# A change to a kernel

A Trainium2 kernel in Tile. Each change is traced through the code before it is run; then its result is given, and at the end why.

## The inputs

From the reference program:

~~~python
D_MODEL = 1024
BATCH = 1
SEQ = 256
DEPTH = 4
GRID_W = 64
CTX_LEN = 256
N_MIXERS = 4
BLOCK = 128
EPS = 1e-6
ROPE_BASE = 10000.0
ADALN_CHUNKS = 6
ATT_HEADS = 16
ATT_KV_HEADS = 4
ATT_GROUP = ATT_HEADS // ATT_KV_HEADS
ATT_HEAD_DIM = D_MODEL // ATT_HEADS
ATT_IN_DIM = (ATT_HEADS + 2 * ATT_KV_HEADS) * ATT_HEAD_DIM
WINDOW = 128
SSM_D_INNER = 2 * D_MODEL
SSM_HEAD_DIM = 64
SSM_HEADS = SSM_D_INNER // SSM_HEAD_DIM
SSM_GROUPS = 4
SSM_HPG = SSM_HEADS // SSM_GROUPS
SSM_STATE = 128
SSM_CONV = 5
SSM_CONV_DIM = SSM_D_INNER + 2 * SSM_GROUPS * SSM_STATE
SSM_IN_DIM = SSM_D_INNER + SSM_CONV_DIM + 2 * SSM_HEADS
ML_HEADS = 8
ML_QK_DIM = D_MODEL // (2 * ML_HEADS)
ML_V_DIM = D_MODEL // ML_HEADS
ML_IN_DIM = 2 * ML_HEADS * ML_QK_DIM + 2 * ML_HEADS * ML_V_DIM + 4 * ML_HEADS
MLA_HEADS = 16
MLA_Q_RANK = D_MODEL // 4
MLA_KV_RANK = D_MODEL // 4
MLA_NOPE = 64
MLA_ROPE = 32
MLA_V = 64
MLA_IN_DIM = MLA_Q_RANK + MLA_KV_RANK + MLA_ROPE
MOE_GROUPS = 4
~~~

The reference program's inputs, by name, type and shape:

~~~text
x: float32 [1, 256, 1024]
c: float32 [1, 1024]
ctx: float32 [1, 256, 1024]
c_ctx: float32 [1024]
norm1_g: float32 [4, 1024]
norm2_g: float32 [4, 1024]
w_mod: float32 [4, 1024, 6144]
b_mod: float32 [4, 6144]
moe_w_group: float32 [4, 1024, 4]
moe_b_group: float32 [4, 4]
moe_w_expert: float32 [4, 1024, 16]
moe_b_expert: float32 [4, 16]
moe_w_gate: float32 [4, 16, 1024, 256]
moe_w_up: float32 [4, 16, 1024, 256]
moe_w_down: float32 [4, 16, 256, 1024]
attn_w_in: float32 [1, 1024, 1536]
attn_sink: float32 [1, 16]
attn_w_out: float32 [1, 1024, 1024]
ssm_w_in: float32 [1, 1024, 5184]
ssm_conv_w: float32 [1, 5, 3072]
ssm_conv_b: float32 [1, 3072]
ssm_dt_bias: float32 [1, 2, 32]
ssm_a_log: float32 [1, 2, 32]
ssm_d: float32 [1, 2, 32]
ssm_norm_g: float32 [1, 2048]
ssm_w_out: float32 [1, 2048, 1024]
mlstm_w_in: float32 [1, 1024, 3104]
mlstm_gate_b: float32 [1, 4, 8]
mlstm_norm_g: float32 [1, 1024]
mlstm_w_out: float32 [1, 1024, 1024]
mla_w_in: float32 [1, 1024, 544]
mla_q_norm_g: float32 [1, 256]
mla_w_q_up: float32 [1, 256, 1536]
mla_kv_norm_g: float32 [1, 256]
mla_w_kv_up: float32 [1, 256, 2048]
mla_w_out: float32 [1, 1024, 1024]
final_norm_g: float32 [1024]
~~~

## The kernel

This version passes the check below. Parts that the changes do not touch are left out, as marked.

~~~python
from collections import deque
from contextlib import ExitStack
import concourse.bass as bass
import concourse.tile as tile
from concourse import mybir
F32 = mybir.dt.float32
F32R = mybir.dt.float32r
BF = mybir.dt.bfloat16
I32 = mybir.dt.int32
AF = mybir.ActivationFunctionType
OP = mybir.AluOpType
AX = mybir.AxisListType
PSUM = bass.MemoryType.PSUM
DRAM = bass.MemoryType.DRAM
D = 1024
# ... lines 16 to 18 left out
class Trunk:
# ... lines 20 to 25 left out
    def setup(self):
        ctx, tc, nc, o = self.ctx, self.tc, self.nc, self.o
        self.const = ctx.enter_context(tc.tile_pool(name="const", bufs=1))
        self.S = ctx.enter_context(tc.tile_pool(name="small", bufs=4))
        self.H = ctx.enter_context(tc.tile_pool(name="stream", bufs=1))
        self.P = ctx.enter_context(tc.tile_pool(name="psum", bufs=1, space=PSUM))
        self.DR = ctx.enter_context(tc.tile_pool(name="dram", bufs=1, space=DRAM))
        if o["manual"]:
            ctx.enter_context(tc.manual_schedule())
        I, K = self.I, self.K
# ... lines 36 to 47 left out
        nc.gpsimd.iota(ij, pattern=[[1, 128]], base=0, channel_multiplier=-1,
                       allow_small_or_imprecise_dtypes=True)
# ... lines 50 to 53 left out
        self.ident = mask(OP.is_equal, F32, "ident")
        self.identb = mask(OP.is_equal, BF, "identb")
        self.ge = mask(OP.is_ge, F32, "mge")
        self.le = mask(OP.is_le, F32, "mle")
# ... lines 58 to 65 left out
        nc.gpsimd.iota(self.slot, pattern=[[1, 128]], base=0, channel_multiplier=0,
                       allow_small_or_imprecise_dtypes=True)
        self.thr = self.const.tile([128, 4, 4], F32, name="thr")
        nc.gpsimd.iota(self.thr, pattern=[[-1, 4], [1, 4]], base=0, channel_multiplier=0,
                       allow_small_or_imprecise_dtypes=True)
        nc.vector.tensor_scalar(self.thr, self.thr, 0.0, TINY, op0=OP.is_ge, op1=OP.mult)
        self.tokv = self.const.tile([128, 4, 2, 2], BF, name="tokv")
        for c, pat, base, cm in ((0, [[0, 4], [0, 2]], 0, 1), (1, [[128, 4], [0, 2]], -4096, 0)):
# ... lines 74 to 76 left out
        nc.gpsimd.iota(self.unit, pattern=[[128, 16]], base=0, channel_multiplier=0,
                       allow_small_or_imprecise_dtypes=True)
        self.odd = self.const.tile([128, 8, 2], F32, name="odd")
        nc.gpsimd.iota(self.odd, pattern=[[0, 8], [64, 2]], base=0, channel_multiplier=0,
                       allow_small_or_imprecise_dtypes=True)
        self.rb = self.const.tile([128, 4, 20], F32, name="rb")
        st = self.const.tile([128, 128], F32, name="vrows", bufs=2)
# ... lines 84 to 92 left out
        ps = self.P.tile([128, 512], F32, name="tr", bufs=2)
# ... lines 94 to 100 left out
        T = lambda nm, shape: self.const.tile(shape, F32, name=nm)
# ... lines 102 to 123 left out
        p2 = self.tr()
# ... lines 125 to 137 left out
    def load_x(self):
        for t in range(4):
            src = self.I["ctx"] if t < 2 else self.I["x"]
# ... lines 141 to 151 left out
    def pool(self, name, side="left"):
        return self.tc.tile_pool(name=name, bufs=1, reuse_waits="tile", side=side)
    def acc(self):
        return self.P.tile([128, 512], F32, name="acc", bufs=3)
    def tr(self):
        return self.P.tile([128, 512], F32, name="tr", bufs=2)
# ... lines 158 to 170 left out
    def mod_round(self, i, r):
        nc, I = self.nc, self.I
        st = {}
        def step(j, load=None):
            if j == 0:
                st["ps"] = self.P.tile([128, 512], F32, name="wm", bufs=1)
            if j == 6:
                st["b"] = (self.const if r == 2 else self.lay).tile([128, 512], F32, name=f"mod{r}", bufs=1)
                (nc.vector if self.o["mv"] else nc.gpsimd).memset(st["b"], 0.0)
                for s in range(2):
                    b = I["b_mod"]
                    src = bass.AP(tensor=b.tensor, offset=b.offset + i * 6 * D + r * 2048,
                                  ap=[[512, 4], [1, 512]])
                    nc.scalar.dma_start(st["b"][s:128:32, :], src)
            src = I["w_mod"][i].rearrange("(p j) n -> p j n", j=8)[:, j, r * 2048:(r + 1) * 2048]
# ... lines 186 to 189 left out
        def fin():
            m = st["b"]
            nc.vector.tensor_add(m, st["ps"], m)
            if r == 0:
# ... lines 194 to 196 left out
                A = self.S.tile([128, 2, 8], F32, name="A1", bufs=2)
# ... lines 198 to 231 left out
    def fill(self, n=1):
# ... lines 233 to 253 left out
    def norm1_tiles(self, pool, hpool):
# ... lines 255 to 257 left out
        for t in range(4):
# ... lines 259 to 266 left out
            for h in range(2):
                ps = self.tr()
                for j in range(4):
                    c = (4 * h + j) * 128
                    tr = nc.tensor.transpose(ps[:, j * 128:(j + 1) * 128], xn[:, c:c + 128], self.ident)
                hf = pool.tile([128, 4, 128], F32, name="hf", bufs=2)
                for j in range(4):
                    a, b = self.A1[:, s, 4 * h + j:4 * h + j + 1], self.B1[:, s, 4 * h + j:4 * h + j + 1]
                    src = ps[:, j * 128:(j + 1) * 128]
# ... lines 276 to 306 left out
    def residual(self, pool, ps, t, c0, scale=None, last=False, bufs=2):
# ... lines 308 to 317 left out
    def out_proj(self, pool, w, lhs, tiles, k0=0, nk=8, scale=None, name="wo", bufs=None, kc=2, n=256, rb=1, gain=None):
        nc = self.nc
        for nb in range(0, D, n):
# ... lines 321 to 323 left out
            W = []
# ... lines 325 to 359 left out
    def route(self, pool, small, i, tiles, C, dense=False):
        nc, I, T = self.nc, self.I, len(tiles)
# ... lines 362 to 366 left out
        S = lambda nm, shape, dt=F32: small.tile([128, *shape], dt, name=nm)
        bias = self.rb[:, i, :]
        G, le = S("lg", [T, 4]), S("le4", [4 * T, 4])
# ... lines 370 to 373 left out
        for ti, t in enumerate(tiles):
# ... lines 375 to 377 left out
            hT.append(self.hT[ti] if ti < 2 else pool.tile([128, 8, 128], F32, name="h2T", bufs=T if dense else 2))
# ... lines 379 to 432 left out
        def weights():
            gm, den = S("gm", [T]), S("den", [T])
            nc.vector.tensor_reduce(gm, G, axis=AX.X, op=OP.max)
            ge = S("gexp", [T, 4])
# ... lines 437 to 555 left out
    def experts_dense(self, pool, i, tiles):
        nc, I = self.nc, self.I
        acc = [pool.tile([128, D], F32, name=f"dacc{ti}") for ti in range(len(tiles))]
        for e in range(16):
# ... lines 560 to 562 left out
            for ti in range(len(tiles)):
# ... lines 564 to 569 left out
                for nb in range(2):
                    py = self.acc()
# ... lines 572 to 604 left out
        pool, name, bufs = self.rings[-1 if self.ne >= 45 else self.ne % len(self.rings)]
# ... lines 606 to 619 left out
    def experts(self, pool, i, tiles, yd, release):
        nc, T = self.nc, len(tiles)
# ... lines 622 to 638 left out
        def fetch(e):
# ... lines 640 to 642 left out
            for h in range(2):
                ps = self.tr()
                for j in range(4):
                    nc.tensor.transpose(ps[:, j * 128:(j + 1) * 128], xg[:, 4 * h + j::8], self.ident)
# ... lines 647 to 663 left out
        def down(wd, a):
            aT = self.act_T(pool, a, True)
            py = [self.core() for _ in range(2)]
            for k in range(2):
                hi, lo = chunk(wd[:, k * D:(k + 1) * D].rearrange("p (b n) -> p b n", b=2))
                for nb in range(2):
                    self.mm3(py[nb], (aT[0][:, k, :], aT[1][:, k, :]), (hi[:, nb, :], lo[:, nb, :]), k == 0, k == 1)
            return py
        def rows(e, py):
            y = pool.tile([128, D], F32, name="y", bufs=self.o["yb"])
            w = self.sw[:, e:e + 1]
            nc.vector.tensor_scalar(y[:, :512], py[0], w, None, op0=OP.mult)
            nc.scalar.activation(y[:, 512:], py[1], AF.Copy, scale=w)
# ... lines 677 to 681 left out
        x, late, y = fetch(0), None, None
        for e in range(15):
# ... lines 684 to 688 left out
            if late:
                y = rows(e - 1, down(*late))
            x, late = nx, now
        po = release()
        sel = xgs[0][:, :512].rearrange("p (t k) -> p t k", t=4)
        pt = self.tr()
        for t in range(4):
            nc.vector.tensor_scalar(sel[:, t], self.slot, self.last[:, t:t + 1], None, op0=OP.is_equal)
            nc.tensor.transpose(pt[:, t * 128:(t + 1) * 128], sel[:, t], self.ident)
# ... lines 698 to 701 left out
        y = rows(14, down(*late))
        keep(14, y, nc.scalar)
        py = down(*gate_up(15, x))
        yh, yl = (po.tile([128, 2, 512], F32R, name="y" + k) for k in "hl")
        for nb in range(2):
            nc.scalar.activation(yh[:, nb], py[nb], AF.Copy, scale=sw)
            nc.vector.scalar_tensor_tensor(yl[:, nb], py[nb], sw, yh[:, nb], op0=OP.mult, op1=OP.subtract)
        return po, sT, yh, yl
    def experts_select(self, pool, i, tiles):
        nc, T = self.nc, len(tiles)
# ... lines 712 to 714 left out
        nc.scalar.activation(identr, self.ident, AF.Copy)
        def fetch(q):
# ... lines 717 to 724 left out
            for j in range(0, 8, 2):
                ps = self.tr()
                for jj in range(2):
                    for n, (t, k) in enumerate((t, k) for t in range(T) for k in range(2)):
# ... lines 729 to 736 left out
        def gate_up(u, x):
            w = [self.expert_weights(i, 2 * u + p) for p in range(2)]
            pg = self.acc()
            for j in range(8):
                for p, r in enumerate(halves):
# ... lines 742 to 744 left out
        def down(u, s, wd, a):
            aT = self.act_T(pool, a)
            ps = self.tr()
# ... lines 748 to 751 left out
            py = [self.core() for _ in range(2)]
            for nb in range(2):
                for k in range(2):
                    for p, r in enumerate(halves):
                        nc.tensor.matmul(py[nb][r, :], aT[:, k, r], wd[p][:, k * D + nb * 512:k * D + nb * 512 + 512],
                                         start=(k == 0), stop=(k == 1))
            w = sw[:, u:u + 1]
            for nb in range(2):
# ... lines 760 to 762 left out
                nc.vector.scalar_tensor_tensor(y, py[nb], w, g2[:, k], op0=OP.mult, op1=OP.mult)
                nc.scalar.activation(hi, y, AF.Copy)
                nc.vector.tensor_sub(lo, y, hi)
                for ti, t in enumerate(tiles):
# ... lines 767 to 770 left out
        xs = fetch(0)
        sw = slot_weights()
        g2 = self.mod_rows(pool, "g2", 2, 1)[1]
        late = None
        for u in range(8):
            if u % 2 and u < 7:
                xs += fetch((u + 1) // 2)
            x, s = xs[u]
            now = gate_up(u, x)
            if late:
                down(u - 1, *late)
            late = s, *now
        down(7, *late)
    def combine(self, pool, sT, yh, yl, yd, tiles):
# ... lines 785 to 787 left out
        for ti, k in self.o["go"]:
# ... lines 789 to 791 left out
            dst, add = ys[ti], dict(compute_op=OP.add) if k else {}
            if k and not ti and self.o["y0"]:
                dst, add = pool.tile([128, D], F32, name="y0"), {}
                first = dst
            last = nc.gpsimd.indirect_dma_start(
                out=dst, out_offset=None, in_=yd,
                in_offset=bass.IndirectOffsetOnAxis(ap=self.ri[:, 2 * ti + k:2 * ti + k + 1], axis=0),
                bounds_check=yd.shape[0] - 1, oob_is_err=True, **add)
        def add(t, after=None):
            x, y, c = self.X[t], ys[t], self.o["cadd"][t]
            for h in range(2):
# ... lines 803 to 807 left out
                if not t and first is not None:
                    nc.tensor.matmul(ps, self.ident, first[:, k], start=False, stop=False)
                nc.tensor.matmul(ps, self.ident, y[:, k], start=False, stop=True)
# ... lines 811 to 838 left out
    def attn_proj(self, pool, w_in, kz, vr, qT):
# ... lines 840 to 844 left out
        def rope(dst, src, t, nh):
            if t < 2:
                nc.scalar.activation(dst, src, AF.Copy)
                return
            c = cosd[:, t - 2, :].unsqueeze(1).to_broadcast([128, nh, 64])
            m = pool.tile([128, nh, 64], F32, name="ropetmp", bufs=2)
            nc.vector.tensor_mul(m, src, c)
            for h in range(2):
                sn = sind[:, t - 2, h * 32:(h + 1) * 32].unsqueeze(1).to_broadcast([128, nh, 32])
                nc.vector.tensor_mul(dst[:, :, h * 32:(h + 1) * 32], src[:, :, (1 - h) * 32:(2 - h) * 32], sn)
            nc.vector.tensor_add(dst, dst, m)
# ... lines 856 to 858 left out
        for nb, W in self.blocks(pool, w_in, D, 512):
            for t in range(4):
                ps = self.acc()
                self.rows_proj(ps[:, :256], W, t)
                tok = slice(t * 128, (t + 1) * 128)
# ... lines 864 to 868 left out
                p2 = self.tr()
                for a in range(2):
                    nc.tensor.transpose(p2[:, a * 128:(a + 1) * 128], kr[:, a * 128:(a + 1) * 128], self.ident)
                for v in range(4):
                    src = p2[halves[v % 2], v // 2 * 128:v // 2 * 128 + 128]
                    own = kz[v][0][halves[v % 2], tok]
                    nc.scalar.activation(own, src, AF.Copy)
                    nc.scalar.activation(kz[v][0][halves[1 - v % 2], tok], src, AF.Copy)
                    for r in halves:
                        nc.vector.tensor_sub(kz[v][1][r, tok], src, own)
        self.fill(self.o["fp"][0])
        for kv, W in self.blocks(pool, w_in, 0, D):
            if kv % 2 == 0:
                qrs = [pool.tile([128, 4, 2, 64], F32, name=f"qr{t}") for t in range(4)]
            for t in range(4):
                ps = self.acc()
                self.rows_proj(ps[:, :256], W, t)
# ... lines 886 to 888 left out
                tok = slice(t * 128, (t + 1) * 128)
                p2 = self.tr()
                for g in range(4):
                    nc.tensor.transpose(p2[:, g * 128:(g + 1) * 128],
                                        qrs[t][:, g].rearrange("p v d -> p (v d)"), self.ident)
                p3 = p2.rearrange("p (g k) -> p g k", g=4)
                for u, r in enumerate(halves):
                    d = qT[kv - 1 + u]
                    nc.scalar.activation(d[r, :, tok], p3[r], AF.Copy)
                    nc.vector.tensor_sub(d[halves[1 - u], :, tok], p3[r], d[r, :, tok])
            self.fill(self.o["fp"][1])
    def attn_core(self, pool, pout, kz, vr, qT):
        nc, I, o = self.nc, self.I, self.o
        sink = pool.tile([128, 16], F32, name="sink")
        nc.gpsimd.dma_start(sink, I["attn_sink"][0:1, :].to_broadcast([128, 16]))
# ... lines 904 to 906 left out
        for m, v in zip(mj, (self.le, self.ge)):
# ... lines 908 to 911 left out
        def probs(t, kv):
            nk = 2 if t < 2 else 4
            tok = slice(t * 128, (t + 1) * 128)
# ... lines 915 to 918 left out
            for g in range(4):
                hd = 4 * kv + g
                ps = self.acc()
                for n in range(2):
                    mark = [nc.tensor.matmul(ps[:, :nk * 128], qT[kv][:, g, tok], kz[kv][n][:, :nk * 128],
# ... lines 924 to 929 left out
                mark.append(nc.vector.tensor_reduce(mx, ps[:, :nk * 128], axis=AX.X, op=OP.max))
                nc.vector.tensor_scalar(nm[:, g:g + 1], mx, -0.125, nsink[:, hd:hd + 1], op0=OP.mult, op1=OP.min)
                p = pool.tile([128, 512], F32, name="p", bufs=o["pb"])
                nc.scalar.activation(p[:, :nk * 128], ps[:, :nk * 128], AF.Exp, bias=nm[:, g:g + 1], scale=0.125,
                                     accum_out=sm[:, g:g + 1])
                pr.append(p)
            nc.vector.tensor_add(es, nm, sink[:, 4 * kv:4 * kv + 4])
            nc.scalar.activation(es, es, AF.Exp)
            nc.vector.tensor_add(sm, sm, es)
            nc.vector.reciprocal(sm, sm)
            marks.append(mark)
            return pr, sm
        def values(t, kv, pr, sm):
            nk = 2 if t < 2 else 4
            tok = slice(t * 128, (t + 1) * 128)
            PT = [pool.tile([128, 2, 4, 128], F32, name="PT", bufs=o["ptb"]) for _ in range(nk // 2)]
            for g in range(4):
                p = pr[g][:, :nk * 128]
                (nc.gpsimd if g in o["pg"] else nc.vector).tensor_scalar(p, p, sm[:, g:g + 1], None, op0=OP.mult)
                p2 = self.tr()
                for k in range(nk):
                    nc.tensor.transpose(p2[:, k * 128:(k + 1) * 128], p[:, k * 128:(k + 1) * 128], self.ident)
# ... lines 952 to 963 left out
            hh, ll = ohi[kv][:, :, tok], olo[kv][:, :, tok]
            nc.scalar.activation(hh, pv, AF.Copy)
            nc.vector.tensor_sub(ll, pv, hh)
        late = None
        for t in range(4):
            for kv in range(4):
                now = t, kv, *probs(t, kv)
                if late:
                    values(*late)
                late = now
                with ExitStack() as behind:
                    for x in marks[-1 - o["fl"]]:
                        behind.enter_context(self.tc.issue_after(x.ins))
                    self.fill(int(o["fc"][4 * t + kv]))
        values(*late)
# ... lines 979 to 987 left out
    def split8(self, pool, tiles, cols, m, name, bufs):
        hi = pool.tile([128, 8, m], F32R, name=name + "_hi", bufs=bufs)
        lo = pool.tile([128, 8, m], F32R, name=name + "_lo", bufs=bufs)
        for q, v in enumerate(tiles):
# ... lines 992 to 995 left out
    def cols_proj(self, ps, W):
        for j in range(8):
            self.mm3(ps, (W[0][:, j, :], W[1][:, j, :]), self.h(j), j == 0, j == 7)
    def halves_proj(self, jobs):
        for c in (0, 256):
            for ps, W in jobs:
                for j in range(8):
                    self.mm3(ps[:, c:c + 256], W[j], self.h(j, c, c + 256), j == 0, j == 7)
    def log1p_exp_neg_abs(self, pool, x, name):
# ... lines 1005 to 1008 left out
        nc.scalar.activation(e, x, AF.Abs)
        nc.scalar.activation(e, e, AF.Exp, scale=-1.0)
        nc.vector.tensor_scalar(u, e, 1.0, None, op0=OP.add)
        nc.vector.scalar_tensor_tensor(e, u, -1.0, e, op0=OP.add, op1=OP.subtract)
        nc.scalar.activation(u, u, AF.Ln)
        nc.vector.tensor_sub(u, u, e)
        return u
    def ssm_gates(self, pool, keep, proj):
        nc, I = self.nc, self.I
        w_in = I["ssm_w_in"][0]
        tiles = [v[:, :, :64] for v in self.wcols(w_in, 5120, 64)]
        W = self.split8(pool, tiles, slice(0, 64), 64, "wdt", 1)
        ps = self.core()
        proj(ps[:64, :], [(W[0][:, j, :], W[1][:, j, :]) for j in range(8)])
        col = self.dtc
        x = pool.tile([64, 512], F32, name="dtx")
        nc.vector.tensor_scalar(x, ps[:64, :], col[:, 0:1], None, op0=OP.add)
        lg = self.log1p_exp_neg_abs(pool, x, ("dte", "dtu"))
        nc.vector.scalar_tensor_tensor(x, x, 0.0, lg, op0=OP.max, op1=OP.add)
# ... lines 1028 to 1036 stand in the diff
            nc.vector.tensor_copy(dst, p2[:, :256].rearrange("p (c h) -> p c h", c=4))
        p2 = self.core()
        for d, m in ((0, self.ge), (1, self.le)):
            nc.tensor.matmul(p2[:, d * 128:(d + 1) * 128], m, a_row[:, :, 32 * d:32 * d + 32], start=True, stop=True)
# ... lines 1041 to 1060 stand in the diff
        y = pool.tile([128, 512], F32, name="cy", bufs=2)
        w = lambda k: self.cw[:, 24 * k + f:24 * k + f + 1]
        if self.o["ac"]:
            nc.scalar.activation(y, ps, AF.Identity, scale=w(2), bias=w(5))
        else:
            nc.vector.tensor_scalar(y, ps, w(2), w(5), op0=OP.mult, op1=OP.add)
        yv, pv = (v.rearrange("p (s n) -> p s n", s=2) for v in (y, ps))
        for k in (0, 1, 3, 4):
            d = k - 2
            a, b = max(0, -d), 256 - max(0, d)
            last = nc.vector.scalar_tensor_tensor(yv[:, :, a:b], pv[:, :, a + d:b + d], w(k), yv[:, :, a:b],
                                                  op0=OP.mult, op1=OP.add)
        nc.scalar.activation(out, y, AF.Tanh)
        nc.vector.scalar_tensor_tensor(out, out, 1.0, y, op0=OP.add, op1=OP.mult)
        return last
    def wpair(self, c0, c1):
        w_in = self.I["ssm_w_in"][0]
        t = self.H.tile([128, 2048], F32, name="w", bufs=self.o["ring"]).rearrange("p (j n) -> p j n", n=128)
        for k, c in enumerate((c0, c1)):
            self.nc.sync.dma_start(t[:, 8 * k:8 * k + 8, :], w_in[:, c:c + 128].rearrange("(j p) n -> p j n", p=128))
        return t
    def cols128(self, pool, ps, t, k):
        for q in range(2):
            for j, w in enumerate(self.split128(pool, t, k, q)):
                self.mm3(ps, w, self.h(4 * q + j), q == 0 and j == 0, q == 1 and j == 3)
    def split128(self, pool, t, k, q, eng=None):
        hi, lo = (pool.tile([128, 4, 128], F32R, name="wc" + n, bufs=4) for n in "hl")
        v = t[:, 8 * k + 4 * q:8 * k + 4 * q + 4, :]
        self.nc.scalar.activation(hi, v, AF.Copy)
        (eng or self.nc.gpsimd).tensor_sub(lo, v, hi)
        return [(hi[:, j, :], lo[:, j, :]) for j in range(4)]
    def ssm_main(self, pool, late, mid, keep, heads):
        nc, o = self.nc, self.o
        T = lambda nm, bufs=1, p=pool: p.tile([128, 512], F32, name=nm, bufs=bufs)
        tok = lambda c: slice(c * 128, (c + 1) * 128)
        seg = lambda v: v.rearrange("p (c l) -> p c l", c=4)
        def bc(g, first=None, between=lambda ins: None):
            BT, CT, Br = T("xs", 3), T("CT", 2), T("Br", 2)
            CB = [T("CBf", 2), T("CBb", 2)]
            w = first or self.wpair(4096 + 128 * g, 4608 + 128 * g)
            for k, out in enumerate((BT, CT)):
                if first:
                    ps = w[k]
                else:
                    ps = self.acc()
                    self.cols128(mid, ps, w, k)
                between(self.conv_silu(pool, ps, 16 + 4 * k + g, out))
            p2 = self.tr()
            for c in range(4):
                nc.tensor.transpose(p2[:, tok(c)], BT[:, tok(c)], self.ident)
            nc.scalar.activation(Br, p2, AF.Copy)
            p2 = self.core()
            for c in range(4):
                nc.tensor.matmul(p2[:, tok(c)], BT[:, tok(c)], CT[:, tok(c)], start=True, stop=True)
            for d, m in ((0, self.ge), (1, self.le)):
                nc.vector.tensor_mul(seg(CB[d]), seg(p2), m.unsqueeze(1).to_broadcast([128, 4, 128]))
            return CT, Br, CB
        def px(ft):
            w = self.wpair(2048 + 128 * ft, 128 * ft)
            ps = self.acc()
            self.cols128(mid, ps, w, 0)
            xs = T("xs", 3)
            self.conv_silu(pool, ps, ft, xs)
            p2 = self.tr()
            for c in range(4):
                nc.tensor.transpose(p2[:, tok(c)], xs[:, tok(c)], self.ident)
            xr = T("xr", 2)
            nc.scalar.activation(xr, p2, AF.Copy)
            ps = self.acc()
            self.cols128(mid, ps, w, 1)
            zt = T("zt", 2, late)
            nc.scalar.activation(zt, ps, AF.Tanh, scale=0.5)
            nc.vector.scalar_tensor_tensor(zt, zt, 1.0, ps, op0=OP.add, op1=OP.mult)
# ... lines 1134 to 1175 stand in the diff
                    c = order[n]
                    nc.tensor.matmul(pq[:, tok(n)], Br[:, tok(c)], ud[d][:, tok(c)], start=True, stop=True)
                sv = late.tile([128, 3, 128], F32, name=f"st{d}")
                nc.scalar.activation(sv[:, 0, :], pq[:, :128], AF.Copy)
                for n in range(1, 3):
                    for h in range(2):
                        e = 32 * d + 2 * ft + h
                        k = slice(64 * h, 64 * h + 64)
# ... lines 1184 to 1200 stand in the diff
            else:
                nc.scalar.activation(zt, y, AF.Square)
                nc.gpsimd.tensor_add(gs, gs, zt)
            hi, lo = (late.tile([128, 512], F32R, name=f"y{k}{ft % 4}") for k in "hl")
            ng = self.ng[:, ft:ft + 1]
            nc.scalar.activation(hi, y, AF.Copy, scale=ng)
            nc.vector.scalar_tensor_tensor(lo, y, ng, hi, op0=OP.mult, op1=OP.subtract)
            return hi, lo
        def out(g, gs, ys):
            pn = self.core()
            for t in range(4):
                nc.tensor.matmul(pn[:, t:t + 1], gs[:, tok(t)], self.onesf[:, 0:1], start=True, stop=True)
            rs = mid.tile([128, 4], F32, name="grstd", bufs=2)
            nc.vector.tensor_scalar(rs, pn[:, 0:4], 1.0 / 512, EPS, op0=OP.mult, op1=OP.add)
            nc.gpsimd.tensor_tensor(rs, rs, self.mhalf.to_broadcast([128, 4]), op=OP.pow)
            self.out_proj(mid, self.I["ssm_w_out"][0], lambda k, t: (ys[k][0][:, tok(t)], ys[k][1][:, tok(t)]), range(4),
                          k0=4 * g, nk=4, scale=lambda t: rs[:, t:t + 1], name="wc", bufs=4, kc=1, n=512, rb=1)
        with self.pool("s_pre", "right") as pre:
            w = self.wpair(4096, 4608)
            first = [self.acc() for _ in range(2)]
            def proj(ps, W):
                self.halves_proj([(ps, W)] + [(first[k], [v for q in range(2) for v in self.split128(mid, w, k, q, nc.vector if o["fv"] else None)])
# ... lines 1223 to 1229 left out
        hpool = heads.enter_context(self.pool("s_head"))
        cur = px(0)
        done = None
        for g in range(4):
            for f in range(4):
                ft = 4 * g + f
                nxt = bc(g + 1) if f == 3 and g < 3 else None
                after = px(ft + 1) if ft < 15 else None
                if f == 0:
                    if done:
                        out(*done)
                    ys, gs = [], T("gsum", 1, late)
                ys.append(head(ft, *cur, *grp, gs, f == 0))
                cur, grp = after, nxt or grp
                self.fill(o["fs"][ft])
            done = g, gs, ys
        return lambda: out(*done)
    def mlstm(self):
        with ExitStack() as left, ExitStack() as right:
# ... lines 1249 to 1253 left out
            with self.pool("m_h") as ph:
# ... lines 1255 to 1260 left out
                with self.pool("m_proj") as pool, self.pool("m_kw") as pk:
                    st = self.mlstm_proj(pool, pk, pq, qT, kT, va, og, gt)
            with self.pool("m_core") as pool:
                self.mlstm_core(pool, pd, qT, kT, va, og, gt, st)
# ... lines 1265 to 1269 left out
    def mlstm_gates(self, pool, keep, gt):
# ... lines 1271 to 1276 left out
        for k in range(2):
# ... lines 1278 to 1284 left out
            jobs.append((self.core()[:64], [(hi[:, j, :], lo[:, j, :]) for j in range(8)]))
        self.halves_proj(jobs)
        for k in range(2):
            x = pool.tile([64, 512], F32, name=f"gx{k}")
            nc.vector.tensor_scalar(x, jobs[k][0], gb[:, k:k + 1], None, op0=OP.add)
            pg.append(x)
        ig, fg = pg
        lg = self.log1p_exp_neg_abs(pool, fg, ("ws", "wint"))
        nc.vector.scalar_tensor_tensor(fg, fg, 0.0, lg, op0=OP.min, op1=OP.subtract)
# ... lines 1294 to 1313 left out
        for d, order in ((0, (0, 1, 2, 3)), (1, (1, 0, 3, 2))):
            q = rows[d]
            for n, c in enumerate(order):
# ... lines 1317 to 1321 left out
                if n < 3:
                    nx = order[n + 1]
                    nc.vector.tensor_add(mp[q, nx:nx + 1], bc[q, last:last + 1], cm[q, last:last + 1])
        self.cmd = self.DR.tile([2, 4, 8, 128], F32, name="cmd")
# ... lines 1326 to 1330 left out
        for v, col in ((ws, cl), (wi, mp)):
            v3, c3 = v.rearrange("p (c n) -> p c n", c=4), col.unsqueeze(2).to_broadcast([64, 4, 128])
# ... lines 1333 to 1336 left out
            nc.scalar.activation(v, v, AF.Exp)
        em = bc
        nc.vector.tensor_add(em, bc, cm)
        nc.scalar.activation(em, em, AF.Exp, scale=-1.0)
        cw = pool.tile([64, 4], F32, name="cw")
        nc.vector.tensor_sub(cw, mp, cl)
        nc.scalar.activation(cw, cw, AF.Exp)
        cwd = self.DR.tile([64, 4], F32, name="cwd")
        nc.gpsimd.dma_start(cwd, cw)
        gt["cw"] = keep.tile([128, 2, 4, 4], F32, name="cwb")
        for h in range(2):
            for d in range(2):
                src = bass.AP(tensor=cwd.tensor, offset=cwd.offset + 128 * d + 4 * h, ap=[[0, 64], [8, 4], [1, 4]])
                nc.gpsimd.dma_start(gt["cw"][64 * h:64 * h + 64, d], src)
        for nm, v in (("r", r), ("ws", ws), ("wi", wi), ("em", em)):
            p2 = self.tr()
            for c in range(4):
                nc.tensor.transpose(p2[:, c * 64:(c + 1) * 64], v[:, c * 128:(c + 1) * 128], self.ident[:64, :64])
            gt[nm] = keep.tile([128, 4, 2, 8], F32, name="g_" + nm)
            nc.vector.tensor_copy(gt[nm], p2[:, :256].rearrange("p (c d h) -> p c d h", c=4, d=2)[:, :, :, :8])
    def mlstm_proj(self, pool, pk, keep, qT, kT, va, og, gt):
        nc, I = self.nc, self.I
        w_in = I["mlstm_w_in"][0]
        for c0, dst, sc in ((0, qT, 1.0), (512, kT, 0.125)):
            tiles = self.wcols(w_in, c0, 512)
            for a in range(4):
                W = self.split8(pool, tiles, slice(128 * a, 128 * a + 128), 128, "split", 3)
                ps = self.acc()
                self.cols_proj(ps, W)
                nc.scalar.activation(dst[a], ps, AF.Copy, scale=sc)
                self.fill(1)
        for t in range(4):
            nc.gpsimd.memset(va[t][:, :, 128:130], 1.0)
        for nb, W in self.blocks(pool, w_in, 1024, 1024):
            for t in range(4):
                ps = self.acc()
                self.rows_proj(ps[:, :256], W, t)
                nc.scalar.activation(va[t][:, 2 * nb:2 * nb + 2, :128], ps[:, :256].rearrange("p (h e) -> p h e", h=2),
                                     AF.Copy)
            self.fill(2)
        st = self.mlstm_states(pk, keep, kT, va, gt)
        for nb, W in self.blocks(pool, w_in, 2048, 1024):
            k = slice(256 * nb, 256 * nb + 256)
            for t in range(4):
                ps = self.acc()
                self.rows_proj(ps[:, :256], W, t)
                nc.scalar.activation(og[t][:, k], ps[:, :256], AF.Tanh, scale=0.5)
            self.fill(self.o["fm"][nb])
        return st
    def mlstm_states(self, pool, keep, kT, va, gt):
        nc = self.nc
        tok = lambda c: slice(c * 128, (c + 1) * 128)
        st = {}
        kw = {}
        for c in range(4):
            p2 = self.tr()
            for a in range(4):
                nc.tensor.transpose(p2[:, a * 128:(a + 1) * 128], kT[a][:, tok(c)], self.ident)
            for d in range(2):
# ... lines 1396 to 1398 left out
                nc.vector.tensor_mul(v.rearrange("p (h e) -> p h e", h=8), p2.rearrange("p (h e) -> p h e", h=8),
                                     gt["ws"][:, c, d, :].unsqueeze(2).to_broadcast([128, 8, 64]))
                kw[c, d] = v
        for d, order in ((0, (0, 1, 2, 3)), (1, (1, 0, 3, 2))):
            for n in range(3):
                c, nx = order[n], order[n + 1]
                s = keep.tile([128, 4, 130], F32, name=f"cst{d}{n}")
                for ab in range(2):
# ... lines 1407 to 1412 left out
                    for a in (2 * ab, 2 * ab + 1):
# ... lines 1414 to 1416 left out
                        else:
                            nc.vector.scalar_tensor_tensor(s[:, a, :], st[c, d][:, a, :], gt["cw"][:, d, a, c:c + 1], v,
                                                           op0=OP.mult, op1=OP.add)
                st[nx, d] = s
        return st
    def mlstm_core(self, pool, pd, qT, kT, va, og, gt, st):
        nc, I = self.nc, self.I
        tok = lambda c: slice(c * 128, (c + 1) * 128)
# ... lines 1425 to 1429 left out
        for f, m in zip(far, (self.ge, self.le)):
            nc.vector.tensor_scalar(f, m, -1.0, NEG, op0=OP.add, op1=OP.mult)
        for c in range(4):
            qz = qzs[c % 2]
            for a in range(4):
                nc.scalar.activation(qz[0:64, 2 * a, :], qT[a][0:64, tok(c)], AF.Copy)
                nc.scalar.activation(qz[64:128, 2 * a + 1, :], qT[a][64:128, tok(c)], AF.Copy)
            SD = []
            for d in range(2):
                m = (pool if c % 2 else pd).tile([128, 8, 128], F32, name="SD", bufs=2)
                nc.gpsimd.dma_start(m.rearrange("p h n -> p (h n)"),
                                    self.cmd[d, c].rearrange("(o h) n -> o (h n)", o=1).to_broadcast([128, D]))
                n = self.o["sdp"]
                if n:
                    nc.gpsimd.tensor_tensor(m[:, 8 - n:], m[:, 8 - n:], far[d].unsqueeze(1).to_broadcast([128, n, 128]), op=OP.add)
                for hd in range(8):
                    r = gt["r"][:, c, d, hd:hd + 1]
                    if hd < 8 - n:
                        nc.vector.scalar_tensor_tensor(m[:, hd], m[:, hd], r, far[d], op0=OP.subtract, op1=OP.add)
                    else:
                        nc.vector.tensor_scalar(m[:, hd], m[:, hd], r, None, op0=OP.subtract)
                nc.scalar.activation(m, m, AF.Exp, scale=-1.0)
                SD.append(m)
            for q in range(2):
                ps = self.core()
                for h in range(4):
                    hd = 4 * q + h
                    nc.tensor.matmul(ps[:, h * 128:(h + 1) * 128], kT[hd // 2][:, tok(c)], qz[:, hd, :],
# ... lines 1458 to 1467 left out
            for h0 in range(0, 8, n):
                hh, cols = slice(h0, h0 + n), slice(h0 * 128, (h0 + n) * 128)
                for hd in range(h0, h0 + n):
# ... lines 1471 to 1473 left out
                    pi = self.core()
                    for d in range(2):
                        if (c, d) in st:
                            nc.tensor.matmul(pi[:, d * 130:d * 130 + 130], qz[:, hd, :], st[c, d][:, hd // 2, :],
                                             start=True, stop=True)
                    for d in range(2):
                        o = slice(d * 130, d * 130 + 130)
                        if (c, d) in st:
                            w = pool.tile([128, 130], F32, name="inter", bufs=4)
                            nc.scalar.activation(w, pi[:, o], AF.Copy, scale=gt["wi"][:, c, d, hd:hd + 1])
# ... lines 1484 to 1486 left out
                dv, nv, sv = den[:, :, hh], num[:, :, hh, 128], ss[:, hh]
# ... lines 1488 to 1490 left out
                for hd in range(h0, h0 + n):
                    k = slice(hd * 128, (hd + 1) * 128)
                    nc.scalar.activation(hs[:, k], num[:, 0, hd, :128], AF.Copy, scale=den[:, 0, hd:hd + 1])
# ... lines 1494 to 1500 left out
                if c < self.o["ms"]:
                    nc.vector.tensor_reduce(sv, sq[:, cols].rearrange("p (h e) -> p h e", e=128), axis=AX.X, op=OP.add)
                nc.vector.tensor_scalar(sv, sv, 1.0 / 128, EPS, op0=OP.mult, op1=OP.add)
                nc.gpsimd.tensor_tensor(sv, sv, self.mhalf.to_broadcast([128, n]), op=OP.pow)
                nc.vector.scalar_tensor_tensor(og[c][:, cols], og[c][:, cols], 1.0, hs[:, cols], op0=OP.add, op1=OP.mult)
                o = og[c][:, cols].rearrange("p (h e) -> p h e", e=128)
                (nc.vector if c >= self.o["mo"] else nc.gpsimd).tensor_mul(o, o, sv.unsqueeze(2).to_broadcast([128, n, 128]))
            with self.tc.issue_after(behind.ins):
                self.fill(self.o["fm"][4 + c])
        self.drain()
    def rows_T(self, pool, x, t, hi, lo, n=8):
        nc = self.nc
        for q in range(0, n, 4):
            ps = self.tr()
            for j in range(4):
                nc.tensor.transpose(ps[:, j * 128:(j + 1) * 128], x[:, (q + j) * 128:(q + j + 1) * 128], self.ident)
# ... lines 1517 to 1553 left out
    def rope32(self, pool, x, t, rp, n):
        nc = self.nc
        co, si = (v[:, t - 2, :].unsqueeze(1).to_broadcast([128, n, 32]) for v in rp)
# ... lines 1557 to 1563 left out
    def mla_down(self, pool, cq, ckv, krT, rp):
# ... lines 1565 to 1569 left out
        def lat(ps, t0, t, g0, dst):
# ... lines 1571 to 1573 left out
            p2 = self.tr()
            for j in range(2):
                nc.tensor.transpose(p2[:, j * 128:(j + 1) * 128], x[:, j * 128:(j + 1) * 128], self.ident)
            f = pool.tile([128, 2, 128], F32, name="lrowT", bufs=2)
            for j in range(2):
                nc.scalar.activation(f[:, j, :], p2[:, j * 128:(j + 1) * 128], AF.Copy, scale=gn[:, g0 + j:g0 + j + 1])
            a, b = (m[:, :, t0 * 128:(t0 + 1) * 128] for m in dst)
            nc.scalar.activation(a, f, AF.Copy)
            nc.vector.tensor_sub(b, f, a)
        W = []
        for j0, n in ((0, 6), (6, 2)):
            v = self.wload(w_in[j0 * 128:(j0 + n) * 128, 256:544].rearrange("(j p) n -> p j n", p=128), [128, n, 288])
            for q in range(0, n, 3):
                m = min(3, n - q)
                hi, lo = self.split(pool, v[:, q:q + m, :], [128, m, 288], name="lkv")
                W += [(hi[:, j, :], lo[:, j, :]) for j in range(m)]
        for t in range(4):
            ps = self.acc()
            self.rows_proj(ps[:, :288], W, t)
# ... lines 1593 to 1595 left out
            if t >= 2:
                self.rope32(pool, kr[t][:, 64:96].unsqueeze(1), t, rp, 1)
        p2 = self.tr()
        for t in range(4):
            nc.tensor.transpose(p2[:96, t * 128:(t + 1) * 128], kr[t], self.ident)
        nc.vector.tensor_copy(krT[64:96, :], p2[64:96, :])
        self.fill(6)
        for _, W in self.blocks(pool, w_in, 0, 256, bufs=2):
# ... lines 1604 to 1608 left out
    def mla_up(self, pool, cq, ckv, krT, rp, kT, vr, qT):
        nc, I = self.nc, self.I
        tok = lambda t: slice(t * 128, (t + 1) * 128)
# ... lines 1612 to 1789 left out
def constants():
    import numpy as np
    c = {}
    for n, rot in (("rope64", 64), ("rope32", 32)):
        row = np.repeat(np.arange(4), 64).astype(np.float32)
        col = np.tile(np.arange(64), 4).astype(np.float32)
# ... lines 1796 to 1807 left out
def kernel(**inputs):
# ... lines 1809 to 1813 left out
    for name in _INS:
        a = _np.ascontiguousarray(inputs[name])
        arrays[f"in_{name}_dram"] = a
        I[name] = nc.dram_tensor(f"in_{name}_dram", a.shape, mybir.dt.from_np(a.dtype), kind="ExternalInput").ap()
# ... lines 1818 to 1826 left out
~~~

## The check

Each version is built for the chip and then run in the instruction-level simulator with its race detector on. The run must end, and the outputs must be finite and agree with the reference within bounds. A version can fail by a data race, a semaphore race, a deadlock, NaN or inf, wrong values, a read of memory that it has not written, or a refusal by the build. The simulator fills memory that was never written with NaN and refuses most reads of bytes that still belong to an earlier tile. Tile gives a tile its slot at its first write; tiles of one tag take their slots in the order in which the code first writes them, while other ready work may be reordered; a deadlock over slots is found when the kernel is built. The race detector takes semaphore waits and drains, with what follows from them, as order. Queue order serves between TensorE's matmuls and transposes, except in the row-tile case below; on another engine it does not order a compute instruction's write after an earlier compute instruction's read, whatever the distance. It also counts as data races, when nothing orders them, two engines on one PSUM bank and 32-partition quadrant, reads included; two matmuls from different row tiles of one tiling mode into one bank and quadrant; and two Pool instructions in which different Q7 cores both read or both write the same 16 partitions, the cores being counted from each operand's start partition. A wait on an engine's compute instruction covers its earlier compute instructions. Most reads of SBUF or PSUM bytes last written under another tensor's name are refused, padding included.

## Change 1, to the kernel above

~~~diff
--- before.py
+++ after.py
@@ -1028,9 +1028,9 @@
         nc.vector.tensor_scalar(lg, x, col[:, 1:2], -1.0, op0=OP.mult, op1=OP.mult)
         yield
         T = lambda nm, p=keep: p.tile([128, 4, 64], F32, name=nm)
-        self.dt, self.ac, self.ddt, self.etot = T("dt_row"), T("ac_row"), T("ddt"), T("etot")
-        a_row = T("a_row", pool)
-        for src, dst in ((x, self.dt), (lg, a_row)):
+        self.lb, self.ddt, self.etot = T("lnb"), T("ddt"), T("etot")
+        dt, ac, a_row = T("dt_row", pool), T("ac_row", pool), T("a_row", pool)
+        for src, dst in ((x, dt), (lg, a_row)):
             p2 = self.tr()
             for c in range(4):
                 nc.tensor.transpose(p2[:, c * 64:(c + 1) * 64], src[:, c * 128:(c + 1) * 128], self.ident[:64, :64])
@@ -1041,20 +1041,29 @@
         nc.tensor.matmul(p2[:, 256:512], self.onesf, a_row, start=True, stop=True)
         yield
         for d in range(2):
-            nc.vector.tensor_copy(self.ac[:, :, 32 * d:32 * d + 32],
+            nc.vector.tensor_copy(ac[:, :, 32 * d:32 * d + 32],
                                   p2[:, d * 128:(d + 1) * 128].rearrange("p (c h) -> p c h", c=4))
         tot = p2[:, 256:512].rearrange("p (c h) -> p c h", c=4)
-        nc.vector.tensor_sub(self.ddt, tot, self.ac)
+        nc.vector.tensor_sub(self.ddt, tot, ac)
         nc.scalar.activation(self.ddt, self.ddt, AF.Exp)
-        nc.vector.tensor_mul(self.ddt, self.ddt, self.dt)
+        nc.vector.tensor_mul(self.ddt, self.ddt, dt)
         nc.scalar.activation(self.etot, tot, AF.Exp)
         p2 = self.tr()
         for c in range(4):
-            nc.tensor.transpose(p2[:64, c * 128:(c + 1) * 128], self.ac[:, c, :], self.ident)
+            nc.tensor.transpose(p2[:64, c * 128:(c + 1) * 128], ac[:, c, :], self.ident)
         acT = pool.tile([64, 512], F32, name="acT")
         nc.vector.tensor_copy(acT, p2[:64, :])
         self.acd = self.DR.tile([64, 512], F32, name="acd")
         nc.gpsimd.dma_start(self.acd, acT)
+        eac = pool.tile([64, 512], F32, name="eacT")
+        nc.scalar.activation(eac[:32, 128:], acT[:32, 128:], AF.Exp)
+        nc.scalar.activation(eac[32:, 256:], acT[32:, 256:], AF.Exp)
+        nc.scalar.activation(eac[32:, 128:256], acT[32:, :128], AF.Exp)
+        self.ead = self.DR.tile([64, 384], F32, name="ead")
+        nc.gpsimd.dma_start(self.ead, eac[:, 128:])
+        nc.vector.tensor_scalar(self.lb, dt, 1e-37, None, op0=OP.max)
+        nc.scalar.activation(self.lb, self.lb, AF.Ln)
+        nc.vector.tensor_sub(self.lb, self.lb, ac)
         yield
     def conv_silu(self, pool, ps, f, out):
         nc = self.nc
@@ -1134,42 +1143,32 @@
             return zt, xs, xr
         def head(ft, zt, xs, xr, CT, Br, CB, gs, first):
             xv = xr.rearrange("p (c h e) -> p c h e", c=4, h=2)
-            ud, CE = [], []
+            E = hpool.tile([128, 2, 384], F32, name="E")
+            ud, M = [], []
+            for d in range(2):
+                e = 32 * d + 2 * ft
+                A = hpool.tile([128, 2, 4, 128], F32, name="A", bufs=4)
+                nc.sync.dma_start(A.rearrange("p h c l -> p (h c l)"),
+                                  self.acd[e:e + 2, :].rearrange("(o h) n -> o (h n)", o=1).to_broadcast([128, 1024]))
+                M.append(A)
+                for h in range(2):
+                    nc.sync.dma_start(E[64 * h:64 * h + 64, d, :], self.ead[e + h:e + h + 1, :].to_broadcast([64, 384]))
             for d in range(2):
                 hs = slice(32 * d + 2 * ft, 32 * d + 2 * ft + 2)
                 v = T("ud", 2, late)
                 (nc.gpsimd if d < o["pud"] else nc.vector).tensor_mul(v.rearrange("p (c h e) -> p c h e", c=4, h=2), xv,
                                      self.ddt[:, :, hs].unsqueeze(3).to_broadcast([128, 4, 2, 64]))
                 ud.append(v)
-                A = hpool.tile([128, 2, 4, 128], F32, name="A", bufs=2)
-                e = 32 * d + 2 * ft
-                nc.sync.dma_start(A.rearrange("p h c l -> p (h c l)"),
-                                  self.acd[e:e + 2, :].rearrange("(o h) n -> o (h n)", o=1).to_broadcast([128, 1024]))
-                CE.append(A)
-            M = hpool.tile([128, 2, 4, 128], F32, name="M", bufs=o["Mb"])
-            W = hpool.tile([128, 2, 4, 128], F32, name="W", bufs=o["Wb"])
-            col = lambda v, d, c, h: v[:, c, 32 * d + 2 * ft + h:32 * d + 2 * ft + h + 1]
-            nc.vector.tensor_sub(M, CE[0], self.ac[:, :, 2 * ft:2 * ft + 2].rearrange("p c h -> p h c").unsqueeze(3)
-                                 .to_broadcast([128, 2, 4, 128]))
-            for h in range(2):
-                for c in range(4):
-                    nc.vector.scalar_tensor_tensor(M[:, h, c], CE[1][:, h, c], col(self.ac, 1, c, h), M[:, h, c],
-                                                   op0=OP.subtract, op1=OP.min)
-                    if c < o["wa"]:
-                        nc.scalar.activation(W[:, h, c], CB[0][:, tok(c)], AF.Copy, scale=col(self.dt, 0, c, h))
-                    else:
-                        nc.gpsimd.tensor_scalar(W[:, h, c], CB[0][:, tok(c)], col(self.dt, 0, c, h), None, op0=OP.mult)
-                    nc.vector.scalar_tensor_tensor(W[:, h, c], CB[1][:, tok(c)], col(self.dt, 1, c, h), W[:, h, c],
-                                                   op0=OP.mult, op1=OP.add)
+            for d in range(2):
+                for h in range(2):
+                    for c in range(4):
+                        k = 32 * d + 2 * ft + h
+                        nc.scalar.activation(M[d][:, h, c], M[d][:, h, c], AF.Exp, bias=self.lb[:, c, k:k + 1])
+                Mh = M[d].rearrange("p h c l -> p h (c l)")
+                nc.vector.scalar_tensor_tensor(Mh, Mh, 1e30, CB[d].unsqueeze(1).to_broadcast([128, 2, 512]),
+                                               op0=OP.min, op1=OP.mult)
             flat = lambda v: v.rearrange("p h c l -> p (h c l)")
-            nc.scalar.activation(flat(M), flat(M), AF.Exp)
-            for h in range(2):
-                (nc.gpsimd if h < o["pmw"] else nc.vector).tensor_mul(M[:, h], M[:, h], W[:, h])
-            for A in CE:
-                nc.scalar.activation(flat(A), flat(A), AF.Exp)
-                Ah = A.rearrange("p h c l -> p h (c l)")
-                nc.gpsimd.tensor_mul(Ah, Ah, CT.unsqueeze(1).to_broadcast([128, 2, 512]))
-            st = {}
+            nc.vector.tensor_add(flat(M[0]), flat(M[0]), flat(M[1]))
             for d, order in ((0, (0, 1, 2, 3)), (1, (1, 0, 3, 2))):
                 pq = self.core()
                 for n in range(3):
@@ -1184,17 +1183,22 @@
                         nc.vector.scalar_tensor_tensor(
                             sv[:, n, k], sv[:, n - 1, k], self.etot[:, order[n], e:e + 1],
                             pq[:, n * 128 + 64 * h:n * 128 + 64 * h + 64], op0=OP.mult, op1=OP.add)
+                pi = self.tr()
                 for n in range(3):
-                    st[d, order[n + 1]] = sv[:, n, :]
+                    c = order[n + 1]
+                    k = tok(c - 1 if c or not d else 0)
+                    nc.tensor.matmul(pi[:, k], sv[:, n, :], CT[:, tok(c)], start=True, stop=True)
+                nc.vector.tensor_mul(E[:, d], E[:, d], pi[:, :384])
             py = self.core()
-            todo = [(c, xr[:, tok(c)], M[:, :, c, :]) for c in range(4)]
-            todo += [(c, st[d, c], CE[d][:, :, c, :]) for d in range(2) for c in range(4) if (d, c) in st]
-            for n, (c, l, r) in enumerate(todo):
+            for c in range(4):
                 for h in range(2):
-                    nc.tensor.matmul(py[64 * h:64 * h + 64, tok(c)], l[:, 64 * h:64 * h + 64], r[:, h, :],
-                                     start=(n == 0), stop=(n == len(todo) - 1))
-            y = T("yg", 1, late)
+                    nc.tensor.matmul(py[64 * h:64 * h + 64, tok(c)], xr[:, 128 * c + 64 * h:128 * c + 64 * h + 64],
+                                     M[0][:, h, c, :], start=True, stop=True)
+            y = xs
             nc.vector.scalar_tensor_tensor(y, xs, self.dsk[:, 0, ft:ft + 1], py, op0=OP.mult, op1=OP.add)
+            nc.vector.tensor_add(y[:, 128:], y[:, 128:], E[:, 0])
+            nc.vector.tensor_add(y[:, :128], y[:, :128], E[:, 1, :128])
+            nc.vector.tensor_add(y[:, 256:], y[:, 256:], E[:, 1, 128:])
             nc.vector.scalar_tensor_tensor(y, y, 0.5, zt, op0=OP.mult, op1=OP.mult)
             if first:
                 nc.scalar.activation(gs, y, AF.Square)
~~~

### Trace

1. The hunks, in order.
- Hunk 1 (`ssm_gates`): `self.lb` joins `keep`; `dt` and `ac` become local tiles of `pool`, [128, 4, 64].
- Hunk 2: renames follow; new `eac` [64, 512] written by three Exp activations, DRAM tile `self.ead` [64, 384], and `self.lb` = ln(max(dt, 1e-37)) − ac.
- Hunk 3 (`head`): new `E` [128, 2, 384]; tag `A` goes from 2 to 4 slots; tags `M` and `W` go; 16 Exp activations with `bias=self.lb`, a min with 1e30, a product with `CB[d]`, then `M[0] += M[1]`.
- Hunk 4: new `pi` on tag `tr`, three matmuls per direction, `E` scaled; `py` matmuls stand alone; `y = xs` replaces tag `yg`; three adds of `E`.

2. Who writes `eac[:, 128:]` before the DMA reads it? Rows 0:32 get columns 128:512. Rows 32:64 get 256:512 from the second activation and 128:256 from the third. All 64 × 384 elements are written under `eacT`, and the source `acT` is filled whole by `tensor_copy(acT, p2[:64, :])`. Input and output start at the same partition, 0 or 32, with 32 partitions each. So `ead` rows 0:32 hold chunks 1, 2, 3 and rows 32:64 hold chunks 0, 2, 3.

3. Is exp(acT) finite? `lg = x * col[:, 1:2] * -1.0`, with `x` a softplus and so positive. The setup of `self.dtc` is left out. The unchanged line `activation(self.etot, tot, AF.Exp)` uses the sum as a decay factor in the state recursion, so `a_row` is taken as negative. Then ac ≤ 0 and `eac` lies in [0, 1].

4. Does the layout of `pi` agree with `E`? `k = tok(c - 1 if c or not d else 0)`.
- d=0, order (0,1,2,3): c = 1, 2, 3 gives k = tok(0), tok(1), tok(2), matching chunks 1, 2, 3.
- d=1, order (1,0,3,2): c = 0, 3, 2 gives tok(0), tok(2), tok(1), so the columns hold chunks 0, 2, 3, matching step 2.

All 384 columns are written in both directions. Each matmul has `start=True`; the Trainium skill, "PSUM — Partial Sum Buffer", states that such a matmul clears written-bits over the bank but not data, so the earlier column blocks keep their values. `pi` has partitions (h, e) from the 128 columns of `sv[:, n, :]`, and `E[64*h:64*h+64, d]` holds head `e + h`. The `tensor_mul` takes one PSUM input on VectorE, which is legal. The adds place `E[:, 0]` on `y[:, 128:]`, `E[:, 1, :128]` on chunk 0 and `E[:, 1, 128:]` on chunks 2, 3. The inter-chunk term is right.

5. DMA indices: ft=0, d=0 reads rows 0, 1; ft=15, d=1 has e = 62 and reads rows 62, 63 of 64. The four DMAs cover all of `E`. `E` has one slot; the next head's first DMA waits for this head's last add, which depends on nothing later. Two `A` tiles per head against four slots leave no cycle. In bytes per partition, `hpool` gains 8192 (`A`) + 3072 (`E`) and loses at least 8192 (`M`, `W`); `keep` loses one 1024-byte tile and `late` loses the 2048 of `yg`. The total cannot be formed and growth is small.

6. Does `y = xs` exhaust tag `xs` (3 slots, shared with `BT`)? At f=3 the code writes `BT` of `bc(g + 1)`, then `xs` of `px(ft + 1)`, while the current `xs` is live: three tiles. `BT` is released inside `bc`. The current `xs` is now held until `scalar_tensor_tensor(lo, y, ng, hi, ...)` in the same head, and the next `px` comes after that head. `hi` and `lo` need the slots freed by `out(*done)`, which is traced before `head` at f=0. No cycle forms. Tag `tr` has two banks, and each `pi` is read at once by the `tensor_mul`.

7. The `py` matmuls write partitions 0:64 or 64:128, columns tok(c), all with K=128, so they are one row tile in two column tiles. No accumulation remains, and all 128 × 512 elements are written once.

8. Is `self.lb` finite? 1e-37 is a normal fp32 value and its logarithm is about −85.2. `ac` is finite. So `lb[s] = ln dt[s] − ac[s]` is finite, and large and positive where ac[s] is far below zero.

9. The intra-chunk exponent. `M[d][s, h, c, l]` = exp(ac_d[l] − ac_d[s] + ln dt_d[s]) for every pair (s, l) of the chunk. The removed code formed both differences and joined them with `op1=OP.min` before the Exp. For s < l the forward difference is ≤ 0 and the backward one ≥ 0; for s > l the reverse holds. The minimum was therefore never positive. That clamp is gone. Each direction now exponentiates its masked triangle too. For d=0, s=127, l=0 the exponent is the sum of |a| over rows 1 to 127, plus ln dt[127].

10. Does it overflow? fp32 exp exceeds its range above 88.7. Over 127 rows that needs a mean of dt·|A| near 0.70 per token, somewhat more once ln dt is added: with dt = 0.05, ln dt = −3.0, the sum must reach 91.7, a mean of 0.72, so |A| near 14.4. The input values for the decay and the dt bias are not printed. There are 64 head-directions (k = 0 to 63) and 4 chunks, so one fast-decaying head is enough. The `1e30` clamp in the change only acts above an exponent of 69.1, which shows that exponents of this size are foreseen. Overflow in some head is likely, not certain.

11. What follows an overflow? The activation writes inf into the `A` tile. The next instruction, `scalar_tensor_tensor(Mh, Mh, 1e30, CB[d]..., op0=OP.min, op1=OP.mult)`, reads it, takes 1e30, and multiplies by `CB[d]`, which is zero there through `self.ge` or `self.le`. The product is 0, so the outputs would stay finite and right. The clamp comes after the Exp, however, so inf stands in SBUF between the two instructions, and the check counts inf on the way as a failure.

12. Valid entries: exponent ≤ ln dt, the result is dt·decay·CB per direction, and on the diagonal both directions add, as `W` did before. Rounding of ac − ac at magnitudes near 100 is about 1e-5 relative, the same order as the removed subtraction. Ordering between ScalarE, VectorE and the DMAs on `A`, `E` and `lb` is drawn by Tile from the tile accesses; removed Pool instructions take no needed wait with them.

13. Weighing. Layouts, coverage, slots and PSUM use close in steps 2 to 7. The one fault found is the unclamped Exp on the masked triangle, met in the first head whose chunk decay passes about 89; it depends on data, not on schedule. If no head reaches it the version would pass, with `tensor_mul(E[:, d], E[:, d], pi[:, :384])` the riskiest access, closed by the `k` line. The forecast is inf written by `activation(M[d][:, h, c], ..., AF.Exp, bias=self.lb...)`.

Verdict before the run: it produces NaN or inf (chance of passing: 36 in 100).

### Result

The version produced NaN or inf.

~~~text
NonfiniteError: dt.float32@A_5854_set:[[1024, 128], [1, 128]]_acted has 6835 nonfinite elements, 41.717529296875%
~~~

## Trying a fix

Steps 10 and 11 found this fault. The message's tile `A`, viewed as 128 by 128, is one `M[d][:, h, c]` block; its 6835 nonfinite elements (41.7%) fit inside one masked triangle of 8128. The repair must bound the exponent before the Exp, since the 1e30 clamp follows it.

~~~diff
--- before.py
+++ after.py
@@ -1164,5 +1164,7 @@
                     for c in range(4):
                         k = 32 * d + 2 * ft + h
-                        nc.scalar.activation(M[d][:, h, c], M[d][:, h, c], AF.Exp, bias=self.lb[:, c, k:k + 1])
+                        nc.vector.tensor_scalar(M[d][:, h, c], M[d][:, h, c], self.lb[:, c, k:k + 1], 60.0,
+                                                op0=OP.add, op1=OP.min)
+                        nc.scalar.activation(M[d][:, h, c], M[d][:, h, c], AF.Exp)
                 Mh = M[d].rearrange("p h c l -> p h (c l)")
                 nc.vector.scalar_tensor_tensor(Mh, Mh, 1e30, CB[d].unsqueeze(1).to_broadcast([128, 2, 512]),
~~~

The Exp now sees at most 60, so it gives at most about 1e26, and the zeros of `CB[d]` remove those entries. Kept entries have exponents of at most ln dt and are untouched by the bound. No tile or slot is added. The remaining risk is rounding: where `ac` reaches several hundred, `lb` rounds at about 3e-5, and even the diagonal carries that error. It is small enough that passing is more likely than not. Chance of passing: 77 in 100.

The patched version passed the check.

The pass confirms that bounding the sum before the Exp cures the fault for the check; the patched version was not run on a chip. The bias is no longer folded into the activation: sixteen VectorE instructions a head now add `lb` and apply the bound. `Mh, Mh, 1e30` with `op0=OP.min` has become idle, since exp(60) is below it, and could shrink to a plain product. The pass does not measure the rounding of `lb`. By the code the masked entries end as 0 with or without the patch, so what it removes is the inf between the Exp and the min, not a wrong output.

## Why change 1 failed

The deciding rule comes from the message: a nonfinite output of an activation is refused at once, whatever a later instruction makes of it. Before the change `op1=OP.min` joined the two directions' differences ahead of the Exp, so the exponent was never positive.

By the code, a chip would likely see no harm: the min turns inf into 1e30 and the zero mask turns that into 0 (not run).

On a chip. Only the checker objects to this; by the code and the pages no harm to the result on a chip follows (not run).

The trace in hindsight. Step 11 decided the case, with step 9 before it. Step 3 took the sign of `a_row` from the `etot` line, since the setup of `self.dtc` is left out; step 10 rested on decay and dt values that are not printed and called overflow likely. The result settles that doubt. Step 12 set the rounding of `lb` beside that of the removed subtraction, which does not hold on the diagonal: there the removed code subtracted `ac` from its own transposed copy, which gives exactly 0, while `lb` is rounded before `ac` is added back. The patched version keeps the `eac`, `E`, `pi` and `y = xs` lines, which supports steps 2 and 4 to 7 in the simulator.

To carry over. When a change moves a triangular mask or a clamp from before an Exp to after it, bound the exponent on the masked entries too wherever it can leave the range of fp32 exp: a sum of decays over 127 rows can pass 88.7 and write inf before the clamp runs.
